# A change to a kernel

A Trainium2 kernel in raw Bass. Each change is traced through the code before it is run; then its result is given, and at the end why.

## The inputs

From the reference program:

~~~python
D_MODEL = 1024
BATCH = 1
SEQ = 256
DEPTH = 2
GRID_W = 64
CTX_LEN = 256
BLOCK = 128
EPS = 1e-6
ROPE_THETA = 10000.0
A_HEADS = 8
A_KV_HEADS = 2
A_HEAD_DIM = 128
A_Q = A_HEADS * A_HEAD_DIM
A_KV = A_KV_HEADS * A_HEAD_DIM
B_WIDTH = 512
B_CONV = 31
EVEN_IN = A_Q + 2 * A_KV + 2 * B_WIDTH
EVEN_OUT = A_Q + B_WIDTH
C_HEADS = 16
C_KV_HEADS = 2
C_HEAD_DIM = 64
C_WINDOW = 128
C_Q = C_HEADS * C_HEAD_DIM
C_KV = C_KV_HEADS * C_HEAD_DIM
D_INNER = 1024
D_HEAD_DIM = 64
D_HEADS = D_INNER // D_HEAD_DIM
D_STATE = 128
D_GROUPS = 2
D_CONV = 5
D_CHUNK = 128
D_XBC = D_INNER + 2 * D_GROUPS * D_STATE
ODD_CTX_LO = C_Q
ODD_CTX_HI = C_Q + 2 * C_KV + D_XBC + 2 * D_HEADS
ODD_IN = ODD_CTX_HI + D_INNER
ODD_OUT = C_Q + D_INNER
FFN_HIDDEN = -(-8 * D_MODEL // (3 * 256)) * 256
kernel_name = 'hybrid_prefix_diffusion_trunk'
~~~

## The kernel

This version passes the check below. Parts that the changes do not touch are left out, as marked.

~~~python
import math
from contextlib import ExitStack
import numpy as np
import concourse.bass as bass
from concourse import mybir
F32 = mybir.dt.float32
F32R = mybir.dt.float32r
ALU = mybir.AluOpType
ACT = mybir.ActivationFunctionType
AX = mybir.AxisListType
P = 128
D = 1024
KD = D // P
LAT = 256
CTX = 256
T = LAT + CTX
TT = T // P
LT = LAT // P
DEPTH = 2
EPS = 1e-6
GRID_W = 64
# ... lines 22 to 24 left out
BT = B_WIDTH // P
C_HEADS, C_HD, C_WINDOW = 16, 64, 128
S_HEADS, S_HD, S_STATE, S_GROUPS, S_CONV = 16, 64, 128, 2, 5
# ... lines 28 to 35 left out
CONST_COLS = {}
# ... lines 37 to 41 left out
        CONST_COLS[name] = (at, n)
        at += n
    return at
CONST_N = _const_layout()
def _rope(head_dim):
    rows = LAT // GRID_W
    row = np.repeat(np.arange(rows), GRID_W).astype(np.float32)
    col = np.tile(np.arange(GRID_W), rows).astype(np.float32)
# ... lines 50 to 92 left out
DWW = 240
VEC_N = 364
SH1, SC1, G1, SH2, SC2, G2 = 0, 8, 16, 24, 32, 40
class Chain:
    def __init__(self, eng, sem):
        self.eng, self.sem, self.n = eng, sem, 0
# ... lines 99 to 102 left out
    def need(self, count):
        self.eng.wait_ge(self.sem, count)
# ... lines 105 to 108 left out
def build_trunk(nc, a, out):
    with ExitStack() as ctx:
# ... lines 111 to 118 left out
        def region(size):
            start = place[0]
            place[0] += (size + 31) // 32 * 32
            assert place[0] <= base + room, (place[0], base + room)
            return start
        def view(name, shape, offset, dtype=F32):
            return nc.alloc_sbuf_tensor_at(name, [P] + list(shape), dtype, offset=offset)
        r_x, r_h, r_big = region(KD * T * 4), region(2 * KD * T * 4), region(2 * 12 * T * 4)
        r_raw, r_split = region(RAW_SLOTS * 8192), region(4 * 8192)
        r_const, r_misc = region(CONST_N * 4), region(29632)
        X = view("X", [KD, T], r_x)
        Hhi = view("Hhi", [KD, T], r_h, F32R)
        Hlo = view("Hlo", [KD, T], r_h + KD * T * 4, F32R)
        hid_hi = view("hid_hi", [12, T], r_big, F32R)
        hid_lo = view("hid_lo", [12, T], r_big + 12 * T * 4, F32R)
# ... lines 134 to 136 left out
        w_hi = view("w_hi", [2, 2048], r_split, F32R)
        w_lo = view("w_lo", [2, 2048], r_split + 16384, F32R)
        const = view("const", [CONST_N], r_const)
        modc = view("modc", [512], region(2048))
        vec = view("vec", [VEC_N], region(VEC_N * 4))
# ... lines 142 to 184 left out
        dts = view("dts", [8, TT * 32], r_misc + 24576)
        dt_, da = dts[:, 6, :], dts[:, 7, :]
        XB = view("XB", [XBC_T, 2, LAT + S_CONV - 1], r_big)
        r_xc = r_big + 24960
        XC = view("XC", [10, T], r_xc)
        Cc = view("Cc", [S_GROUPS, LAT], r_xc + 10 * T * 4)
        HF = view("HF", [2, KD, T], r_h)
        XS = [HF[:, t // 2, 4 * (t % 2):4 * (t % 2) + 4, LAT:T] for t in range(TT)]
        XDT = [[HF[:, c, 4 * d:4 * d + 4, 0:LAT] for d in range(2)] for c in range(LT)]
        state = view("state", [4, 2, 512], r_big)
        Btok = view("Btok", [TT, S_GROUPS * S_STATE], r_big + 12288)
        XW = view("XW", [2, S_INNER], r_big + 16384)
        Cd = view("Cd", [4, 512], r_big + 16384)
        Dcol = view("Dcol", [KD], region(32))
# ... lines 199 to 212 stand in the diff
        f_gate = view("f_gate", [2, T], r_misc)
        f_h = view("f_h", [2, T], r_misc + 4096)
        otile = view("otile", [LT, D], r_h)
        def cst(name, lo=0, hi=None, p0=0, p1=P):
            s, n = CONST_COLS[name]
            return const[p0:p1, s + lo:s + (n if hi is None else hi)]
        acc = psum("acc", [P, 4, 512])
        pmod = psum("pmod", [P, 512])
        p5 = psum("p5", [P, 512])
# ... lines 222 to 227 left out
        def s(name):
            if name not in S:
                S[name] = sem(name)
            return S[name]
        raw_loaded = [s(f"raw_loaded{i}") for i in range(RAW_SLOTS)]
        hi_split, lo_split, block_done = s("hi_split"), s("lo_split"), s("block_done")
# ... lines 234 to 251 left out
        for n, (_, src, col) in enumerate(blocksA):
# ... lines 253 to 261 left out
        NW = lambda: sum(i[0] == "w" for i in stream)
# ... lines 263 to 274 left out
        stream += [("w", src, 0, KD, col, 32 if kind == "dt" else BC) for kind, src, col in blocksC]
        C_OUT = NW()
# ... lines 277 to 279 left out
            stream += [("mod", 1, j, k) for k in range(KD)]
        stream += od_out_blocks[1:]
# ... lines 282 to 288 stand in the diff
        w_index = {r: n for n, r in enumerate(w_raw)}
        m_index = {r: n for n, r in enumerate(m_raw)}
# ... lines 291 to 305 left out
        def small_rows(eng, part):
            for slot, r0, n, src in VECTORS[part::2]:
                eng.dma_start(vrow[r0:r0 + n, slot, :], src).then_inc(s("small_loaded"), 16)
# ... lines 309 to 313 left out
        def _(sp):
            for t in range(0, TT, LT):
                src = (a["x"] if t < LT else a["ctx"])[0]
                sp.dma_start(xin[:, t:t + LT, :], src.rearrange("(t p) d -> p t d", p=P)).then_inc(s("x_loaded"), 16)
# ... lines 318 to 326 left out
            def load(r):
                item = stream[r]
                free(r)
                if item[0] == "mod":
                    _, l, j, k = item
# ... lines 332 to 334 left out
                else:
                    _, src, k0, kt, col, cols = item
# ... lines 337 to 360 left out
            for r in range(FF[0][0]):
                if r == KD + 2:
                    first = sum(CONST_COLS["spread"])
                    sp.dma_start(const[:, first:], a["const"][:, first:]).then_inc(s("tables_loaded"), 16)
# ... lines 365 to 376 left out
            for half in range(2):
                for c in range(LT):
                    sp.wait_ge(*((s("out_first"), c + 1) if half == 0 else (s(f"out_ready{c}"), 1)))
                    cols = slice(512 * half, 512 * half + 512)
                    sp.dma_start(out[0, c * P:(c + 1) * P, cols], otile[:, c, cols]).then_inc(s("out_stored"), 16)
            sp.wait_ge(s("out_stored"), 16 * 2 * LT)
        def splitters(eng, kind):
            def split(w, it=None):
# ... lines 385 to 387 left out
                if kind == "hi":
                    eng.wait_ge(raw_loaded[r % RAW_SLOTS], at(16 * (r // RAW_SLOTS + 1), it, 16))
                    if w >= 2:
                        eng.wait_ge(block_done, at(w - 1, it, 4))
                    nc.scalar.activation(w_hi[:, w % 2, 0:n], raw[:, r % RAW_SLOTS, 0:n], ACT.Copy).then_inc(hi_split, 1)
                else:
                    eng.wait_ge(hi_split, at(w + 1, it, 4))
                    nc.vector.tensor_tensor(w_lo[:, w % 2, 0:n], raw[:, r % RAW_SLOTS, 0:n],
                                            w_hi[:, w % 2, 0:n].bitcast(F32), ALU.subtract).then_inc(lo_split, 1)
            return split
        def conv_C(i):
            if i < 10:
                return (XC[:, i, :].rearrange("p (s t) -> p s t", s=2), lambda tap: XB[:, i, :, tap:tap + LAT])
            return Cc[:, i - 10, :], lambda tap: XB[:, i, 0, tap:tap + LAT]
        XS_BANK = (p5, pmod, p5, pmod, p7, p5, pmod, p7)
# ... lines 403 to 414 stand in the diff
            return vec[:, CVW + XBC_T * tap + i:CVW + XBC_T * tap + i + 1]
        reads = {"act": 0, "dve": 0}
        A_READS, C_READS = [], []
        for kind, _, _ in blocksA:
# ... lines 419 to 434 left out
        for kind, _, _ in blocksC:
# ... lines 436 to 442 left out
        def _(pool):
            step = Chain(pool, s("pool_step"))
            nc.gpsimd.memset(U[:, :, :, :], 0.0).then_inc(s("pads_A"), 1)
            def norm_lo(n, t):
                for f in range(KD):
# ... lines 448 to 452 left out
                    nc.gpsimd.tensor_tensor(Hlo[:, f, 0:t], n_h[:, f % 4, 0:t], Hhi[:, f, 0:t].bitcast(F32),
                                            ALU.subtract).then_inc(s("h_lo"), 1)
# ... lines 455 to 458 left out
            def conv_A(o, i, first, bias):
                y = o.rearrange("p (s t) -> p s t", s=2)
                for tap in range(first, B_CONV):
                    col = DWW + tap * BT + i
# ... lines 463 to 477 left out
            for i in range(8, XBC_T):
# ... lines 479 to 482 left out
                for tap in range(1, S_CONV):
                    step(nc.gpsimd.tensor_scalar(z, src(tap), cvw(tap, i), 0.0, ALU.mult, ALU.add))
                    ins = nc.gpsimd.tensor_tensor(o, o, z, ALU.add)
                    if tap < S_CONV - 1:
# ... lines 487 to 507 stand in the diff
            step = Chain(act, s("act_step"))
            split = splitters(act, "hi")
            A = nc.scalar.activation
            first = sum(CONST_COLS["spread"])
            act.dma_start(const[:, 0:first], a["const"][:, 0:first]).then_inc(s("const_loaded"), 16)
# ... lines 513 to 517 left out
            def square(n, f, t, updates=0):
# ... lines 519 to 522 left out
                A(n_sq[:, f % 2, 0:t], X[:, f, 0:t], ACT.Square).then_inc(s("sq_ready"), 1)
            for f in range(1, KD, 2):
                act.wait_ge(s("xT_done"), f + 1)
                A(X[:, f, :], acc[:, f % 4, :], ACT.Copy).then_inc(s("xT_act"), 1)
# ... lines 527 to 535 left out
            def norm(n, t, block):
                root(n, t)
                split(block)
                for f in range(KD):
                    act.wait_ge(s("h_ready"), KD * n + f + 1)
                    A(Hhi[:, f, 0:t], n_h[:, f % 4, 0:t], ACT.Copy).then_inc(s("h_hi"), 1)
            root(0, T)
            split(0)
            for f in range(KD):
                act.wait_ge(s("h_ready"), f + 1)
                A(Hhi[:, f, :], n_h[:, f % 4, :], ACT.Copy).then_inc(s("h_hi"), 1)
            nk = 0
            for n, (kind, _, _) in enumerate(blocksA):
                split(n + 1)
                lo = 2 * (n % 2)
                if kind in ("g", "k", "q"):
                    act.wait_ge(block_done, n + 1)
                if kind == "g":
                    A(sgate[:, 2 * n:2 * n + 2, :], acc[:, lo:lo + 2, :], ACT.Sigmoid).then_inc(read_act, 1)
# ... lines 555 to 564 left out
                if nk == 2 and kind == "q":
                    act.wait_ge(s("aux_done"), 1)
                    for h in range(A_KV):
                        A(krt[:, h, :], (p5, p7)[h][:, :], ACT.Sqrt, scale=1.0 / A_HD, bias=epsc[:, 0:1])\
                            .then_inc(s("krt_ready"), 1)
# ... lines 570 to 572 left out
            def attention(layer, units, O_hi, tile_units, pr, prT, nk_of, qcol, at_end, sink=None, between=None):
                n0 = layer * 32
                def out_hi(tile):
                    act.wait_ge(s("pv_done"), n0 + tile_units * (tile + 1))
                    w = tile_units * P if layer == 0 else LAT
                    A(O_hi[:, tile, 0:w], po[tile % 2][:, 0:w], ACT.Copy).then_inc(s("o_hi"), 1)
                def exp(u):
# ... lines 580 to 586 left out
                    if sink is not None:
                        A(sm[:, u % 3, 3:4], sink(u), ACT.Exp, bias=sm[:, u % 3, 1:2]).then_inc(s("sink_done"), 1)
# ... lines 589 to 637 left out
            def ffn(l, t):
                w = FF[l][1]
                for half, nt in enumerate(HALF):
# ... lines 641 to 645 left out
                    def up(w, q, it, pair, per, hcol):
                        split(w + q + 2, it)
                        act.wait_ge(read_dve, at(FFN_READS[l][2 * half]["dve"] + pair + 1, it, per))
                        A(hcol, f_h[:, :, 0:t], ACT.Copy).then_inc(s("hid_hi_done"), 1)
# ... lines 650 to 679 left out
            def xs_copy(k):
                act.wait_ge(s("xsT_done"), k + 1)
                A(xs_half(k), XS_BANK[k][:, :].rearrange("p (b n) -> p b n", b=2), ACT.Copy).then_inc(s("xs_act"), 1)
            for n, (kind, _, _) in enumerate(blocksC):
# ... lines 684 to 686 left out
                if n == 4:
# ... lines 688 to 691 left out
                    A(dts[:, 2, 0:32], ALOG, ACT.Exp).then_inc(s("spexp_ready"), 1)
# ... lines 693 to 703 left out
                act.wait_ge(block_done, w + n + 1)
                if kind == "x":
# ... lines 706 to 716 left out
                    else:
                        A(XB[:, 10:12, 0, 2:2 + LAT], acc[:, lo:lo + 2, 0:LAT], ACT.Copy).then_inc(read_act, 1)
                elif kind == "dt":
                    A(dtT[0:32, :], acc[0:32, lo, :], ACT.Copy).then_inc(read_act, 1)
                elif kind == "kv":
                    step(A(sqK, acc[:, lo, :].rearrange("p (s t) -> p s t", s=2), ACT.Square))
                    step(A(Kc[:, :], acc[:, lo, :], ACT.Copy, scale=vec[:, CKG:CKG + 1]))
                    A(vT[:, :], acc[:, lo + 1, :], ACT.Copy).then_inc(read_act, 1)
                elif kind == "q":
                    if nq >= 2:
                        act.wait_ge(s("aux_done"), 5 + nq)
                    step(A(sqQ[nq % 2], acc[:, lo:lo + 2, 0:LAT], ACT.Square))
                    A(Q[:, 2 * nq:2 * nq + 2, :], acc[:, lo:lo + 2, 0:LAT], ACT.Copy, scale=vec[:, CQG:CQG + 1])\
                        .then_inc(read_act, 1)
                    if nq == 0:
                        act.wait_ge(s("aux_done"), 6)
                        A(kroot, p5[:, :].rearrange("p (s t) -> p s t", s=2), ACT.Sqrt, scale=1.0 / C_HD, bias=epsc[:, 0:1])\
                            .then_inc(s("krt_ready"), 1)
                        act.wait_ge(s("vT_done"), 1)
# ... lines 736 to 743 stand in the diff
                    f = 2 * (n - 12)
                    A(Z[:, f:f + 2, :], acc[:, lo:lo + 2, 0:LAT], ACT.Silu).then_inc(read_act, 1)
            for k in range(4):
                act.wait_ge(s("xw_used"), (2, 2, 5, 5)[k])
                A(state[:, k // 2 * 2, k % 2, :], stbank[k // 2 * 4 + k % 2], ACT.Copy).then_inc(s("state_act"), 1)
            act.wait_ge(s("xw_used"), 6)
            def square_y(b):
                for f in (2 * b, 2 * b + 1):
                    act.wait_ge(s("yg_ready"), f + 1)
# ... lines 753 to 764 stand in the diff
            act.wait_ge(s("qsc_copied"), 1)
            A(qsc[:, 0:LT, :], qsc[:, 0:LT, :], ACT.Sqrt, scale=1.0 / C_HD, bias=epsc[:, 0:1]).then_inc(s("qsc_root"), 1)
            act.wait_ge(s("ssy_mm"), KD)
            A(yrs[:, :], pmod[:, 0:LAT], ACT.Sqrt, scale=1.0 / S_INNER, bias=epsc[:, 0:1]).then_inc(s("yrt_ready"), 1)
            def gated_hi(u):
                if 2 <= u < 2 + KD:
                    act.wait_ge(s("yn_C"), u - 1)
                    A(mixC_hi[:, 8 + u - 2, :], yN[:, u % 2, :], ACT.Copy).then_inc(s("mixC_hi_done"), 1)
# ... lines 773 to 779 left out
            act.wait_ge(s("oT_done1"), 4 * LT)
            A(otile[:, 1, 512:1024], OUT_BANK[1][1][:, :], ACT.Copy).then_inc(s("out_ready1"), 1)
        @block.vector
        def _(dve):
# ... lines 784 to 790 left out
            for f in range(0, KD, 2):
                dve.wait_ge(s("xT_done"), f + 1)
                V_.tensor_copy(X[:, f, :], acc[:, f % 4, :]).then_inc(s("xT_dve"), 1)
            GROUPS = [(l, j) for l in range(DEPTH) for j in range(3)]
            def mod_copy(n):
                dve.wait_ge(mod_used, KD * (n + 1))
                V_.tensor_copy(modc[:, :], pmod[:, :]).then_inc(s("modc_ready"), 1)
# ... lines 798 to 865 left out
            def conv_taps(n):
                for _ in range(min(n, len(taps))):
# ... lines 868 to 877 left out
                    else:
                        col = vec[:, DWW + tap * BT + i:DWW + tap * BT + i + 1]
# ... lines 880 to 932 left out
            def attention(layer, O_hi, O_lo, pr, nk_of, qcol, at_end, sink=None, between=None):
# ... lines 934 to 964 left out
                def out_lo(tile):
                    dve.wait_ge(s("o_hi"), 8 * layer + tile + 1)
                    w = T if layer == 0 else LAT
                    V_.tensor_tensor(O_lo[:, tile, 0:w], po[tile % 2][:, 0:w], O_hi[:, tile, 0:w].bitcast(F32),
                                     ALU.subtract).then_inc(s("o_lo"), 1)
# ... lines 970 to 991 left out
            def conv_norm():
# ... lines 993 to 997 left out
                for n, i in enumerate(CONV_ORDER):
                    dve.wait_ge(s("mixA_hi"), n + 1)
                    V_.tensor_tensor(hid_lo[:, 8 + i, :], yz[:, i % 2, :], hid_hi[:, 8 + i, :].bitcast(F32),
                                     ALU.subtract).then_inc(s("mixA_lo"), 1)
            attention(0, hid_hi, hid_lo, prob, lambda u: (0, 4) if u % 4 < 2 else (2, 2),
                      lambda u: qsc[:, u % 4, u // 4:u // 4 + 1], conv_norm, between=conv_centre)
            def update(l, g0, pair, m, t, it=None):
                for i in range(2):
                    for v in range(t // LAT):
# ... lines 1007 to 1012 left out
                        ins = V_.scalar_tensor_tensor(out=xs, in0=acc[:, 2 * pair + i, cols], scalar=gt, in1=xs,
                                                      op0=ALU.mult, op1=ALU.add)
                ins.then_inc(read_dve, 1)
            def out_projection(w, l, t, first=0):
                for n, (pair, _) in enumerate(OUT_ORDER[l]):
                    if n >= first:
                        split(w + n + 1)
                    if n in (2, 3, 5, 7):
                        dve.wait_ge(block_done, w + n + 1)
                        update(l, G1, pair % 2, 2 * pair, t)
# ... lines 1023 to 1028 stand in the diff
                for half, nt in enumerate(HALF):
                    R = FFN_READS[l][2 * half]
                    def up(w, q, it, pair, per, hi, lo):
                        split(w + q + 1, it)
                        dve.wait_ge(block_done, at(w + q + 1, it, 4))
                        dve.wait_ge(read_act, at(R["act"] + pair + 1, it, per))
                        V_.tensor_tensor(f_h[:, :, 0:t], acc[:, 2:4, 0:t], f_gate[:, :, 0:t], ALU.mult)\
# ... lines 1036 to 1038 left out
                        V_.tensor_tensor(lo, f_h[:, :, 0:t], hi.bitcast(F32), ALU.subtract).then_inc(s("hid_lo_done"), 1)
# ... lines 1040 to 1051 left out
                    if half == 0:
                        with dve.Fori(0, 2) as it:
                            for q in range(4):
                                split(w + q + 2, it)
                                if q % 2:
                                    dve.wait_ge(block_done, at(w + q + 1, it, 4))
                                    update(l, G2, q // 2, 2 * (q // 2), t, it)
                    else:
                        for q in range(8):
                            if q and (l == 0 or q < 7):
                                split(w + q + 1)
                            if q % 2:
                                dve.wait_ge(block_done, w + q + 1)
                                update(l, G2, (q // 2) % 2, 2 * (q // 2), t)
                            if l == 1 and q == 6:
                                dve.wait_ge(s("oT_done0"), 4 * LT)
# ... lines 1068 to 1072 left out
            def softplus():
# ... lines 1074 to 1086 left out
                V_.scalar_tensor_tensor(out=by_tile(da), in0=by_tile(dt_), scalar=-1.0,
                                        in1=dts[:, 2, 0:32].unsqueeze(1).to_broadcast([P, TT, 32]), op0=ALU.mult,
                                        op1=ALU.mult).then_inc(s("da_ready"), 1)
# ... lines 1090 to 1096 stand in the diff
            def btok_copy(k):
                dve.wait_ge(s("bT_done"), k + 1)
                t = XS_TILES[2 * k]
                V_.tensor_copy(Btok[:, t:t + 2, :], (p6, p5)[k][:, :].rearrange("p (t n) -> p t n", t=2))\
                    .then_inc(s("btok_ready"), 1)
            def xw(n):
                t = SRC[n][0]
# ... lines 1104 to 1110 left out
                V_.tensor_tensor(XW[:, n % 2, :].rearrange("p (b h n) -> p b h n", b=4, h=4), by_head(XS[t]),
                                 head_cols(DW[:, n, :]), ALU.mult).then_inc(s("xw_ready"), 1)
            norm(2, T)
            w = C_IN
            for n, (kind, _, _) in enumerate(blocksC):
                split(w + n + 1)
                if n == 13:
                    dve.wait_ge(s("aux_done"), 10)
                    V_.tensor_copy(qrowC, p7[0:16, 0:LAT]).then_inc(s("qrow_ready"), 1)
# ... lines 1120 to 1138 left out
                if n == 3:
                    dve.wait_ge(s("dtT_done"), 1)
                    dve.wait_ge(s("rows_loaded"), 64)
                    V_.tensor_tensor(dts[:, 0, :].rearrange("p (t h) -> p t h", t=TT),
                                     p7[:, 0:TT * 32].rearrange("p (t h) -> p t h", t=TT),
                                     DTB.unsqueeze(1).to_broadcast([P, TT, 32]), ALU.add).then_inc(s("dt_ready"), 1)
                if n == 6:
                    softplus()
                if n == 8:
                    dve.wait_ge(s("aux_done"), 6)
                    rope(Kc[:, 0:LAT], p6[:, 0:LAT], modc[:, 0:LAT], cst("cosC"), cst("sinC"))
                    dve.wait_ge(s("krt_ready"), 3)
# ... lines 1151 to 1158 left out
                if n in (1, 3, 4, 5):
# ... lines 1160 to 1162 left out
                    for tap in range(S_CONV):
                        for i in (2 * j, 2 * j + 1):
# ... lines 1165 to 1170 left out
                                                              op0=ALU.mult, op1=ALU.add)
                            if tap == S_CONV - 1:
# ... lines 1173 to 1178 stand in the diff
                    rope(Q[:, 2 * nq:2 * nq + 2, :], p6[:, :].rearrange("p (s t) -> p s t", s=2), ropeC, both(cst("cosC")),
                         both(cst("sinC")))
# ... lines 1181 to 1190 stand in the diff
            def join(k, used):
                dve.wait_ge(s("state_act"), 2 * k)
                dve.wait_ge(s("xw_used"), used)
# ... lines 1194 to 1200 stand in the diff
                ins.then_inc(s("state_dve"), 1)
            xw(2)
# ... lines 1203 to 1206 left out
            join(1, 3)
            xw(5)
# ... lines 1209 to 1224 stand in the diff
                for i in range(2):
                    f = 2 * b + i
                    y = XC[:, f, 0:LAT]
# ... lines 1228 to 1247 stand in the diff
            dve.wait_ge(s("qsc_root"), 2)
            step(V_.reciprocal(qsc[:, 0:LT, :], qsc[:, 0:LT, :]))
            step(V_.tensor_scalar(qsc[:, 0:LT, :], qsc[:, 0:LT, :], C_HD ** -0.5, None, ALU.mult))
            def gated_norm(u):
# ... lines 1252 to 1254 left out
                if 3 <= u < 3 + KD:
                    f = u - 3
                    dve.wait_ge(s("mixC_hi_done"), f + 1)
                    V_.tensor_tensor(mixC_lo[:, 8 + f, :], yN[:, f % 2, :], mixC_hi[:, 8 + f, :].bitcast(F32),
                                     ALU.subtract).then_inc(s("mixC_lo_done"), 1)
# ... lines 1260 to 1273 left out
            dve.wait_ge(s("oT_done1"), 4 * LT)
            V_.tensor_copy(otile[:, 0, 512:1024], OUT_BANK[1][0][:, :]).then_inc(s("out_ready0"), 1)
        @block.tensor
        def _(pe):
            mm = nc.tensor.matmul
            ident = cst("ident")
            def T_(o, x, n=P):
                return nc.tensor.transpose(o, x, cst("ident", 0, n, 0, n))
# ... lines 1282 to 1493 left out
            def out_turn(half):
                for b in range(4):
# ... lines 1496 to 1498 left out
                    for c in range(LT):
                        T_(OUT_BANK[half][c][:, b * P:(b + 1) * P], X[:, f, c * P:(c + 1) * P])\
                            .then_inc(s(f"oT_done{half}"), 1)
            def ffn(l, t):
                w = FF[l][1]
                hid = sum(HALF) // 2 * l
                for half, nt in enumerate(HALF):
# ... lines 1506 to 1508 left out
                    def up_or_gate(w, q, it, pair, per):
# ... lines 1510 to 1513 left out
                        product([acc[:, 2 * side + m, 0:t] for m in range(2)], w_h, w_l, H(t), KD,
                                ready=stream_in(2 * l + 1) if half == 0 and q == 0 else None).then_inc(block_done, 1)
# ... lines 1516 to 1526 left out
                    def ffn_out(w, q, it, per, pair_use):
# ... lines 1528 to 1535 left out
                        product([acc[:, q // 2 % 2 * 2 + m, 0:t] for m in range(2)], w_h, w_l,
                                lambda j: (hid_hi[:, kt * (q % 2) + j, 0:t], hid_lo[:, kt * (q % 2) + j, 0:t]),
                                kt, first=(q % 2 == 0), last=(q % 2 == 1)).then_inc(block_done, 1)
# ... lines 1539 to 1551 left out
            def auxC(m):
                if m == 0:
                    pe.wait_ge(read_act, C_READS[7][1])
                    mm(p5[:, :], cst("pair"), sqK, start=True, stop=True)
                    mm(p6[:, 0:LAT], cst("rotC"), Kc[:, 0:LAT], start=True, stop=True).then_inc(s("aux_done"), 1)
# ... lines 1557 to 1573 left out
            def b_turn(k):
                pe.wait_ge(s("xc_ready"), XBC_T)
                for b in range(4):
# ... lines 1577 to 1582 stand in the diff
                lo = 2 * (n % 2)
                if n >= 2:
                    who, count = C_READS[n - 2]
# ... lines 1586 to 1588 left out
                if kind == "dt":
                    for k in range(KD):
                        xh, xl = H(T)(k)
                        for p_, (wt, xt) in enumerate(((w_h, xh), (w_h, xl), (w_l, xh))):
# ... lines 1593 to 1598 left out
                ins.then_inc(block_done, 1)
# ... lines 1600 to 1608 left out
                if n == 8:
                    for t in range(TT):
                        ins = T_(pmod[:, t * P:(t + 1) * P], vT[:, t * P:(t + 1) * P])
                    ins.then_inc(s("vT_done"), 1)
                if n == 9:
                    pe.wait_ge(s("da_ready"), 1)
                    pe.wait_ge(s("v_ready"), 1)
                    da_of = lambda t, d: dts[:, 7, 32 * t + 16 * d:32 * t + 16 * d + 16]
                    for k, parts in enumerate(CUM):
# ... lines 1618 to 1626 stand in the diff
                if n == 13:
                    pe.wait_ge(s("qrow_ready"), 2)
                    pe.wait_ge(s("rope_done"), 10)
                    for t in range(LT):
                        ins = T_(p6[:, 16 * t:16 * t + 16], qrowC[:, t * P:(t + 1) * P], 16)
# ... lines 1632 to 1645 left out
                    b_turn(0)
            pe.wait_ge(s("xs_act"), 3)
            b_turn(1)
            pe.wait_ge(s("xs_dve"), 4)
            for n in range(4):
                c, g = n // 2, n % 2
                ins = mm(pmod[:, n * P:(n + 1) * P], XC[:, 8 + g, c * P:(c + 1) * P], Cc[:, g, c * P:(c + 1) * P],
                         start=True, stop=True)
            ins.then_inc(s("cb_mm"), 1)
            pe.wait_ge(read_act, after_C_in["act"])
            pe.wait_ge(read_dve, after_C_in["dve"])
            pe.wait_ge(s("btok_ready"), 2)
            for n, (t, k, first, last) in enumerate(((2, 0, 1, 0), (3, 0, 0, 1), (0, 1, 1, 1), (2, 2, 1, 0), (3, 2, 0, 1),
# ... lines 1659 to 1708 stand in the diff
            pe.wait_ge(s("k2_ready"), 1)
            pe.wait_ge(s("yg_ready"), KD)
            pe.wait_ge(s("cexp_ready"), 16)
            def scoresC(u):
                tile, t, e = u // 4, (u // 2) % 2, u % 2
                rows_ = slice(64 * e, 64 * e + 64)
                mm(sbank[u % 3], Q[rows_, tile, t * P:(t + 1) * P], K2[rows_, tile // 4, :], start=True, stop=False,
                   skip_group_check=True)
                o = 1 - t
                return mm(sbank[u % 3][:, o * P:(o + 1) * P], ident, cst("mask", t * P, (t + 1) * P), start=False,
                          stop=True, skip_group_check=True)
            attention(1, lambda u: (0, 4), scoresC, lambda u, j: Vc[:, j, (u // 16) * C_HD:(u // 16 + 1) * C_HD], probC,
                      probTC, lambda u: po[(u // 4) % 2][64 * (u % 2):64 * (u % 2) + 64,
                                                       ((u // 2) % 2) * P:((u // 2) % 2 + 1) * P])
            for n in range(1, 8):
# ... lines 1724 to 1737 stand in the diff
POOL_TAPS = 21
CONV_DVE = (BT - 1) * B_CONV - (B_CONV - POOL_TAPS) + 1
OUT_ORDER = ([(0, 0), (1, 0), (0, 1), (1, 1), (2, 0), (2, 1), (3, 0), (3, 1)],
             [(0, 1), (1, 1), (0, 0), (1, 0), (2, 1), (2, 0), (3, 1), (3, 0)])
CONV_ORDER = (2, 3, 0, 1)
MOD_STEPS = ({**{u: u for u in range(8)}, **{u: u - 2 for u in range(10, 18)}},
             {16 * g + u: 8 * g + k for g in range(2) for k, u in enumerate((1, 2, 4, 6, 8, 10, 12, 13))})
# ... lines 1745 to 1761 left out
~~~

## The check

Each version is built for the chip and then run in the instruction-level simulator with its race detector on. The run must end, and the outputs must be finite and agree with the reference within bounds. A version can fail by a data race, a semaphore race, a deadlock, NaN or inf, wrong values, a read of memory that it has not written, or a refusal by the build. The simulator fills memory that was never written with NaN and refuses most reads of bytes that still belong to an earlier tile.

## Change 1, to the kernel above

~~~diff
--- before.py
+++ after.py
@@ -199,14 +199,16 @@
         ysq = view("ysq", [2, LAT], r_misc + 24576 + 512)
         yrs = view("yrs", [LAT], r_h + 26624)
         yN = view("yN", [2, LAT], r_h + 27648)
-        EX = view("EX", [12, 16], r_xc + 22528)
-        PL = view("PL", [4, 16], r_xc + 22528 + 768)
-        DW = view("DW", [6, 16], r_xc + 22528 + 1024)
-        CB = X[:, :, LAT:LAT + P]
+        EX = view("EX", [8, 16], r_xc + 22528)
+        DW = view("DW", [6, 16], r_xc + 22528 + 512)
+        sel = view("sel", [2, 32], r_misc + 28672, F32R)
+        acsR = view("acsR", [KD, T], r_x, F32R)
+        acs = acsR[0:64, 4:8, LAT + P:T]
+        CB = X[:, 0:4, LAT:T]
         sqQ = [X[:, 2 * i:2 * i + 2, LAT:T] for i in range(2)]
         sqK = X[:, 4:6, LAT:T]
         kroot = X[:, 6:8, LAT:T]
-        qrowC = X[0:16, 4, LAT:T]
+        qrowC = X[0:16, 0, LAT:T]
         ropeC = modc[:, :].rearrange("p (s t) -> p s t", s=2)
         probC = view("probC", [3, T], r_h + 16384)
         probTC = view("probTC", [2, T], r_h + 22528)
@@ -282,7 +284,6 @@
         add_ffn(1)
         A_OUT = len(blocksA)
         idle = (C_OUT + 1) % 2 * 8192
-        rx = view("rx", [4, 512], r_split + idle)
         seg = view("seg", [4, 512], r_split + 16384 + idle)
         w_raw = [r for r, i in enumerate(stream) if i[0] == "w"]
         m_raw = [r for r, i in enumerate(stream) if i[0] == "mod"]
@@ -403,12 +404,12 @@
         ROT_BANK = (p6, p5)
         OUT_BANK = ((p5, p6), (p7, pmod))
         RB = (p5, p6, p7)
+        by_head2 = lambda x: x.rearrange("p (e t) -> p e t", e=2)
         def xs_half(k):
             return XS[XS_TILES[k // 2]][:, 2 * (k % 2):2 * (k % 2) + 2, :]
         def decayed_C(eng, k):
-            b, c, _ = SEG[k]
-            cv = Cd[:, k % 4, :].rearrange("p (h i) -> p h i", h=4)
-            return eng.tensor_tensor(cv, cv, Cc[:, b // 2, c * P:(c + 1) * P].unsqueeze(1).to_broadcast([P, 4, P]), ALU.mult)
+            cv = by_head2(Cd[:, k % 4, :])
+            return eng.tensor_tensor(cv, cv, Cc[:, k // 8, :].unsqueeze(1).to_broadcast([P, 2, LAT]), ALU.mult)
         def x_block(j):
             return j + (j > 0)
         def cvw(tap, i):
@@ -487,21 +488,9 @@
                         step(ins)
                 ins.then_inc(s("conv_C_pool"), 1)
                 pool.wait_ge(s("conv_C_pool"), i - 7)
-            pool.wait_ge(block_done, C_OUT)
-            pool.wait_ge(s("da_ready"), 1)
-            for k, (b, c, d) in enumerate(SEG):
-                if k >= 4:
-                    pool.wait_ge(s("R_mm"), k - 3)
-                at_ = 32 * c + 16 * d + 4 * b
-                nc.gpsimd.tensor_tensor(rx[:, k % 4, :].rearrange("p (h i) -> p h i", h=4),
-                                        cst(("upto", "from")[d]).unsqueeze(1).to_broadcast([P, 4, P]),
-                                        dts[:, 7, at_:at_ + 4].unsqueeze(2).to_broadcast([P, 4, P]), ALU.mult)\
-                    .then_inc(s("rx_ready"), 1)
-                if k >= 4 and k % 2:
-                    pool.wait_ge(s("cexp_ready"), k - 3)
-                    decayed_C(nc.gpsimd, k - 4).then_inc(s("cd_pool"), 1)
-            pool.wait_ge(s("cexp_ready"), 14)
-            decayed_C(nc.gpsimd, 13).then_inc(s("cd_pool"), 1)
+            for k in range(1, 16, 2):
+                pool.wait_ge(s("cexp_ready"), k + 1)
+                decayed_C(nc.gpsimd, k).then_inc(s("cd_pool"), 1)
             norm_lo(3, LAT)
         @block.scalar
         def _(act):
@@ -736,8 +725,8 @@
                         A(Vc[:, :, :], pmod[:, :].rearrange("p (t n) -> p t n", t=TT), ACT.Copy).then_inc(s("v_ready"), 1)
                     if nq == 2:
                         act.wait_ge(s("cum_mm"), 1)
-                        step(A(PL[:, :, :], pmod[:, 64:128].rearrange("p (n h) -> p n h", n=4), ACT.Copy))
-                        A(EX[:, :, :], pmod[:, 0:192].rearrange("p (n h) -> p n h", n=12), ACT.Exp)\
+                        A(acs, p5[0:64, :].rearrange("p (n i) -> p n i", n=4), ACT.Copy).then_inc(s("acs_hi"), 1)
+                        A(EX[:, :, :], pmod[:, 0:128].rearrange("p (n h) -> p n h", n=8), ACT.Exp)\
                             .then_inc(s("ex_ready"), 1)
                     nq += 1
                 elif kind == "z":
@@ -753,12 +742,19 @@
                     if f >= 2:
                         act.wait_ge(s("ssy_mm"), f - 1)
                     A(ysq[:, f % 2, :], XC[:, f, 0:LAT], ACT.Square).then_inc(s("ysq_ready"), 1)
-            for k in range(16):
-                act.wait_ge(s("seg_ready"), k + 1)
-                A(seg[:, k % 4, :], seg[:, k % 4, :], ACT.Exp).then_inc(s("decay_ready"), 1)
+            def start_decay(k):
+                act.wait_ge(s("R_mm"), k + 1)
                 if k >= 4:
                     act.wait_ge(s("inter_mm"), k - 3)
                 A(Cd[:, k % 4, :], RB[k % 3][:, :], ACT.Exp).then_inc(s("cexp_ready"), 1)
+            start_decay(0)
+            for k in range(16):
+                if k + 1 < 16:
+                    start_decay(k + 1)
+                act.wait_ge(s("seg_mm"), k + 1)
+                if k >= 4:
+                    act.wait_ge(s("intra_mm"), k - 3)
+                A(seg[:, k % 4, :], RB[k % 3][:, :], ACT.Exp).then_inc(s("decay_ready"), 1)
                 if k % 4 == 1 and k > 4:
                     square_y(k // 4 - 1)
             square_y(3)
@@ -1023,6 +1019,11 @@
             out_projection(A_OUT, 0, T, 1)
             norm(1, T)
             split(FF[0][1] + 1)
+            for q in range(2):
+                rows_ = slice(32 * q, 32 * q + 32)
+                for n, sign in enumerate((1.0, -1.0)):
+                    V_.tensor_scalar(sel[rows_, n, :], cst("ident", 32 * q, 32 * q + 32, 32 * q, 32 * q + 32), sign, None,
+                                     ALU.mult).then_inc(s("sel_ready"), 1)
             def ffn(l, t):
                 w = FF[l][1]
                 hid = sum(HALF) // 2 * l
@@ -1090,7 +1091,7 @@
             dt_of = lambda t, d: dts[:, 6, 32 * t + 16 * d:32 * t + 16 * d + 16]
             by_head = lambda x: x.rearrange("p b (h n) -> p b h n", n=S_HD)
             head_cols = lambda x: x.rearrange("p (b h) -> p b h", b=4).unsqueeze(3).to_broadcast([P, 4, 4, S_HD])
-            SRC = ((2, 0, 0), (3, 0, 1), (0, 0, 10), (2, 1, 2), (3, 1, 3), (1, 1, 11))
+            SRC = ((2, 0, 0), (3, 0, 1), (0, 0, 6), (2, 1, 2), (3, 1, 3), (1, 1, 7))
             def xs_copy(k):
                 dve.wait_ge(s("xsT_done"), k + 1)
                 V_.tensor_copy(xs_half(k), XS_BANK[k][:, :].rearrange("p (b n) -> p b n", b=2)).then_inc(s("xs_dve"), 1)
@@ -1173,6 +1174,10 @@
                                 ins.then_inc(s("conv_C_dve"), 1)
                             else:
                                 step(ins)
+                if n == 11:
+                    dve.wait_ge(s("acs_hi"), 1)
+                    V_.tensor_tensor(acs[32:64, :, :], p5[32:64, :].rearrange("p (n i) -> p n i", n=4),
+                                     acs[32:64, :, :].bitcast(F32), ALU.subtract).then_inc(s("acs_ready"), 1)
                 if 9 <= n <= 12:
                     nq = n - 9
                     dve.wait_ge(s("aux_done"), 7 + nq)
@@ -1181,10 +1186,11 @@
             dve.wait_ge(s("bT_done"), 2)
             btok_copy(1)
             dve.wait_ge(s("cb_mm"), 1)
-            pcb = pmod[:, :].rearrange("p (n i) -> p n i", n=4)
             for d, tri in ((0, "upto"), (1, "from")):
-                V_.tensor_tensor(CB[:, 4 * d:4 * d + 4, :], pcb, cst(tri).unsqueeze(1).to_broadcast([P, 4, P]),
-                                 ALU.mult).then_inc(s("cb_ready"), 1)
+                for c in range(LT):
+                    V_.tensor_tensor(CB[:, 2 * d:2 * d + 2, c * P:(c + 1) * P],
+                                     pmod[:, c * LAT:(c + 1) * LAT].rearrange("p (g i) -> p g i", g=2),
+                                     cst(tri).unsqueeze(1).to_broadcast([P, 2, P]), ALU.mult).then_inc(s("cb_ready"), 1)
             def xdt(c, d):
                 V_.tensor_tensor(by_head(XDT[c][d]), by_head(XS[c]), head_cols(dt_of(c, d)), ALU.mult)\
                     .then_inc(s("xdt_ready"), 1)
@@ -1194,7 +1200,7 @@
                 to, frm = state[:, 2 * k - 1, :, :], state[:, 2 * k - 2, :, :]
                 step(V_.tensor_tensor(to.rearrange("p g (h n) -> p (g h) n", n=S_HD),
                                       frm.rearrange("p g (h n) -> p (g h) n", n=S_HD),
-                                      EX[:, 7 + k, :].unsqueeze(2).to_broadcast([P, S_HEADS, S_HD]), ALU.mult))
+                                      EX[:, 3 + k, :].unsqueeze(2).to_broadcast([P, S_HEADS, S_HD]), ALU.mult))
                 for g in range(2):
                     ins = V_.tensor_tensor(state[:, 2 * k - 1, g, :], state[:, 2 * k - 1, g, :],
                                            stbank[4 * k - 2 + g], ALU.add)
@@ -1209,16 +1215,6 @@
             xdt(1, 1)
             xdt(0, 1)
             join(2, 6)
-            def segments(k):
-                b, c, d = SEG[k]
-                dve.wait_ge(s("R_mm"), k + 1)
-                if k >= 4:
-                    dve.wait_ge(s("intra_mm"), k - 3)
-                for h in range(4):
-                    col = PL[:, 2 * d + c, 4 * b + h:4 * b + h + 1]
-                    ins = V_.tensor_scalar(seg[:, k % 4, h * P:(h + 1) * P], RB[k % 3][:, h * P:(h + 1) * P], col, 0.0,
-                                           ALU.subtract, ALU.min)
-                ins.then_inc(s("seg_ready"), 1)
             def gate_y(b):
                 dve.wait_ge(s("intra_mm"), 4 * b + 4)
                 dve.wait_ge(s("inter_mm"), 4 * b + 4)
@@ -1228,20 +1224,16 @@
                     step(V_.scalar_tensor_tensor(out=y, in0=y, scalar=Dcol[:, f:f + 1],
                                                  in1=acc[:, b, i * LAT:(i + 1) * LAT], op0=ALU.mult, op1=ALU.add))
                     V_.tensor_tensor(y, y, Z[:, f, :], ALU.mult).then_inc(s("yg_ready"), 1)
-            segments(0)
-            segments(1)
             for k in range(16):
-                b, c, d = SEG[k]
-                heads4 = lambda x: x.rearrange("p (h i) -> p h i", h=4)
+                q, d = k // 2, k % 2
                 dve.wait_ge(s("decay_ready"), k + 1)
-                sv = heads4(seg[:, k % 4, :])
-                V_.tensor_tensor(sv, sv, CB[:, 4 * d + 2 * c + b // 2, :].unsqueeze(1).to_broadcast([P, 4, P]), ALU.mult)\
+                sv = by_head2(seg[:, k % 4, :])
+                cb = CB[:, 2 * d + q // 4, :].unsqueeze(1).to_broadcast([P, 2, LAT])
+                V_.scalar_tensor_tensor(out=sv, in0=sv, scalar=1.0, in1=cb, op0=ALU.min, op1=ALU.mult)\
                     .then_inc(s("m_ready"), 1)
-                if k % 2 == 0 or k == 15:
+                if k % 2 == 0:
                     dve.wait_ge(s("cexp_ready"), k + 1)
                     decayed_C(V_, k).then_inc(s("cd_dve"), 1)
-                if k + 2 < 16:
-                    segments(k + 2)
                 if k % 4 == 0 and k:
                     gate_y(k // 4 - 1)
             gate_y(3)
@@ -1577,6 +1569,8 @@
                     t, g = XS_TILES[2 * k] + b // 2, b % 2
                     ins = T_((p6, p5)[k][:, b * P:(b + 1) * P], XC[:, 8 + g, t * P:(t + 1) * P])
                 ins.then_inc(s("bT_done"), 1)
+            up_at, _ = CONST_COLS["upto"]
+            both_ways = const[:, up_at:up_at + 2 * P]
             w = C_IN
             pe.wait_ge(read_dve, FFN_READS[0][3]["dve"] + 4)
             for n, (kind, _, _) in enumerate(blocksC):
@@ -1618,9 +1612,14 @@
                         for i, (tri, t, d) in enumerate(parts):
                             ins = mm(pmod[:, 16 * k:16 * k + 16], cst(tri), da_of(t, d), start=(i == 0),
                                      stop=(i == len(parts) - 1))
+                    pe.wait_ge(s("krt_ready"), 3)
+                    for t in range(LT):
+                        for half in range(2):
+                            ins = mm(p5[32 * half:32 * half + 32, t * LAT:(t + 1) * LAT], dts[:, 7, 32 * t:32 * t + 32],
+                                     both_ways, start=True, stop=True)
                     ins.then_inc(s("cum_mm"), 1)
                 if n == 12:
-                    pe.wait_ge(s("krt_ready"), 3)
+                    pe.wait_ge(s("acs_ready"), 1)
                     pe.wait_ge(s("ex_ready"), 1)
                     xs_turn(0)
                     xs_turn(1)
@@ -1659,50 +1658,70 @@
                                                      (1, 3, 1, 1))):
                 pe.wait_ge(s("xw_ready"), n + 1)
                 if n == 5:
-                    pe.wait_ge(s("cb_ready"), 2)
+                    pe.wait_ge(s("cb_ready"), 4)
                     pe.wait_ge(s("xs_act"), 4)
                 for g in range(2):
                     ins = mm(stbank[2 * k + g], Btok[:, t, g * P:(g + 1) * P], XW[:, n % 2, g * 512:(g + 1) * 512],
                              start=bool(first), stop=bool(last))
                 ins.then_inc(s("xw_used"), 1)
             def decays(k):
+                q, d = k // 2, k % 2
                 if k >= 3:
-                    pe.wait_ge(s("cexp_ready"), k - 2)
-                pe.wait_ge(s("rx_ready"), k + 1)
-                mm(RB[k % 3][:, :], cst("ones"), rx[:, k % 4, :], start=True, stop=True).then_inc(s("R_mm"), 1)
+                    pe.wait_ge(s("decay_ready"), k - 2)
+                for e in range(2):
+                    r = 16 * d + 2 * q + e
+                    ins = mm(RB[k % 3][:, e * LAT:(e + 1) * LAT].rearrange("p (c i) -> p c i", c=LT), sel[0:64, 0, r:r + 1].to_broadcast([64, P]), acs[:, d:4:2, :],
+                             start=(e == 0), stop=False, skip_group_check=True)
+                ins.then_inc(s("R_mm"), 1)
+            def segments(k):
+                q, d = k // 2, k % 2
+                pe.wait_ge(s("cexp_ready"), k + 1)
+                r = 16 * d + 2 * q
+                rb = RB[k % 3][:, :].rearrange("p (h c i) -> p h c i", h=2, c=LT)
+                for c in range(LT):
+                    ins = mm(rb[:, :, c, :], acs[:, 2 * c + d, :],
+                             sel[0:64, 1, r:r + 2].unsqueeze(2).to_broadcast([64, 2, P]), start=False, stop=(c == 1),
+                             skip_group_check=True)
+                ins.then_inc(s("seg_mm"), 1)
             def sum_y(b):
                 for f in (2 * b, 2 * b + 1):
                     pe.wait_ge(s("ysq_ready"), f + 1)
                     mm(pmod[:, 0:LAT], cst("ones"), ysq[:, f % 2, :], start=(f == 0), stop=(f == KD - 1))\
                         .then_inc(s("ssy_mm"), 1)
+            pe.wait_ge(s("sel_ready"), 4)
             pe.wait_ge(s("state_act"), 4)
             decays(0)
             decays(1)
-            pe.wait_ge(s("state_dve"), 2)
-            decays(2)
+            segments(0)
             for k in range(16):
-                b, c, d = SEG[k]
-                if k < 4:
-                    pe.wait_ge(s("xdt_ready"), k + 1)
-                st = SEG_STATE[(c, d)]
-                outs = [acc[64 * (h % 2):64 * (h % 2) + 64, b, h // 2 * LAT + c * P:h // 2 * LAT + (c + 1) * P]
-                        for h in range(4)]
+                q, d = k // 2, k % 2
+                if k + 1 < 16:
+                    segments(k + 1)
+                if k and k + 2 < 16:
+                    decays(k + 2)
+                if k < 2:
+                    pe.wait_ge(s("xdt_ready"), 2 * k + 2)
+                outs = [(c, e, acc[64 * e:64 * e + 64, q // 2, q % 2 * LAT + c * P:q % 2 * LAT + (c + 1) * P])
+                        for c in range(LT) for e in range(2)]
                 pe.wait_ge(s("m_ready"), k + 1)
-                for h in range(4):
-                    ins = mm(outs[h], XDT[c][d][:, b, h * S_HD:(h + 1) * S_HD], seg[:, k % 4, h * P:(h + 1) * P],
-                             start=(k % 4 == 0 and h < 2), stop=False, skip_group_check=True)
+                if k == 0:
+                    pe.wait_ge(s("state_dve"), 1)
+                for c, e, o in outs:
+                    at_ = (2 * (q % 2) + e) * S_HD
+                    ins = mm(o, XDT[c][d][:, q // 2, at_:at_ + S_HD], seg[:, k % 4, (2 * e + c) * P:(2 * e + c + 1) * P],
+                             start=(k % 4 == 0 and c == 0), stop=False, skip_group_check=True)
                 ins.then_inc(s("intra_mm"), 1)
-                if k % 2 and k < 15:
-                    pe.wait_ge(s("cd_pool"), k // 2 + 1)
-                else:
-                    pe.wait_ge(s("cd_dve"), (k + 1) // 2 + 1)
-                for h in range(4):
-                    hh = 4 * (b % 2) + h
-                    ins = mm(outs[h], state[:, st, b // 2, hh * S_HD:(hh + 1) * S_HD], Cd[:, k % 4, h * P:(h + 1) * P],
-                             start=False, stop=(k % 4 == 3), skip_group_check=True)
+                if k == 0:
+                    pe.wait_ge(s("state_dve"), 2)
+                pe.wait_ge(s("cd_pool") if k % 2 else s("cd_dve"), k // 2 + 1)
+                for c, e, o in outs:
+                    at_ = (2 * (q % 4) + e) * S_HD
+                    ins = mm(o, state[:, SEG_STATE[(c, d)], q // 4, at_:at_ + S_HD],
+                             Cd[:, k % 4, (2 * e + c) * P:(2 * e + c + 1) * P], start=False, stop=(k % 4 == 3),
+                             skip_group_check=True)
                 ins.then_inc(s("inter_mm"), 1)
-                if k + 3 < 16:
-                    decays(k + 3)
+                if k == 0:
+                    decays(2)
                 if k % 4 == 2 and k > 4:
                     sum_y(k // 4 - 1)
             sum_y(3)
@@ -1724,14 +1743,11 @@
                 out_block(1, n)
             ffn(1, LAT)
             out_turn(1)
-SEG = [(b, c, d) for b in range(4) for c, d in ((0, 0), (1, 0), (1, 1), (0, 1))]
 SEG_STATE = {(0, 0): 0, (1, 0): 1, (1, 1): 2, (0, 1): 3}
 XS_TILES = (2, 3, 0, 1)
 CUM = [
     (("after", 2, 0), ("ones", 3, 0)), (("after", 3, 0),),
     (("before", 2, 1),), (("before", 3, 1), ("ones", 2, 1)),
-    (("upto", 0, 0),), (("upto", 1, 0),),
-    (("from", 0, 1),), (("from", 1, 1),),
     (("ones", 0, 0),), (("ones", 1, 1),),
     (("after", 0, 0),), (("before", 1, 1),),
 ]
~~~

### Trace

1. Hunks in order.
- Views: EX goes to 8 rows, PL is dropped, DW moves. `sel` is at r_misc+28672, and `acs` is rows 0:64 of X chunks 4..7, columns 384..511. CB is X chunks 0..3, columns 256..511. qrowC moves to chunk 0.
- `rx` is dropped; `by_head2` is added and `decayed_C` works per head pair.
- Pool: the rx loop goes; decayed_C runs for odd k.
- ACT: acs copy, EX of 128 columns, a new decay/segment exp loop.
- DVE: four sel writes, the acs low part, four CB writes, EX row 3+k, SRC rows 6 and 7, min after exp.
- PE: `both_ways`, cumulative matmuls into p5, a new `decays`/`segments` pipeline over RB, new head order.
- SEG and two CUM pairs are removed.

2. Spaces. dts is 8·128·4 = 4096 bytes from 24576, ending at 28672, where sel begins. sel is 256 bytes and ends at 28928, inside 29632. Whether a hidden view shares those bytes is in left-out lines. EX is 512 bytes, so DW at +512 abuts it; DW ends at r_xc+22528+896, relative to r_big 48384, below 49152.

3. CUM indices. The new list is 0..3 context, 4 and 5 `ones`, 6 `after 0`, 7 `before 1`. SRC uses 0,1,6,2,3,7; join(1) uses 3+1=4 and join(2) uses 5. Rows 6, 7, 4 and 5 were each 4 higher before (10, 11, 8, 9), so all agree.

4. Does acs overwrite live kroot or sqK? ACT waits `aux_done` 6 before writing kroot, so sqK has been read. acs is written at n=10 after `block_done` w+11. That block needs lo_split of weight w+10, which DVE issues in `split(w + n + 1)` at n=9, behind its printed n=8 wait on `krt_ready` 3. VectorE is strict FIFO. The exact kroot read lines are left out but follow that n=8 wait.

5. qrowC now lies on sqQ[0]. DVE writes it after `aux_done` 10, the last q's aux, so the squares are consumed. CB overwrites qrowC after `cb_mm`, which PE issues after the n=13 transposes; matmuls complete in program order.

6. p5. PE waits `krt_ready` 3 before writing p5[0:64], so ACT's kroot read is over. Output columns t·256+d·128 make n=2t+d in acs. Each `start=True` clears bits, not data, per the Trainium skill's PSUM page, so t=0 values survive t=1. ACT copies, DVE subtracts rows 32:64 (one PSUM input, one SBUF) and `acs_ready` gates PE at n=12 before xs_turn(0) reuses p5. `both_ways` needs "from" placed right after "upto"; that layout is left out.

7. Does the n=9..12 handshake hang? PE n=9 needs ACT n=8; ACT n=10 needs PE n=9; DVE n=11 needs ACT n=10; PE n=12 needs DVE n=11. The weight split for block 12 is issued at the start of DVE n=11. No cycle.

8. Values. `decays(k)`: sel row r=16d+2q+e picks hi row r and lo row 32+r; acs[:, d:4:2] gives chunks 0 and 1 of direction d. The result is R at (e,c,i). `segments` adds −acs[j] with sel[...,1,r:r+2] over [64,2,128] into (h,c,i), giving R_i − R_j. Both parts are in K=64, so nearly fp32 precision remains. Seg and Cd slices `(2 * e + c) * P` match.

9. Flags. e=0 starts and clears the bank; e=1 has bits clear and overwrites; segments accumulate on set bits. ACT's read between them is ordered by `R_mm` and `cexp_ready`, and on the chip a synchronised mid-group read is allowed.

10. Pipeline by hand. PE: decays 0, 1; segments(0) on cexp 1. k=0: segments(1) on cexp 2, m_ready 1, intra, cd_dve 1, inter, decays(2). ACT: cexp 1, cexp 2, decay_ready 1, then waits R_mm 3, which needs m_ready 1 and cd_dve 1. k=1: segments(2) on cexp 3, decays(3) on decay_ready 1. k=7: segments(8) on cexp 9, given by ACT k=7 after R_mm 9, which is decays(8) at PE k=6. k=14: segments(15) on cexp 16, from ACT k=14 after R_mm 16, decays(15) at PE k=13. k=15 has neither. No cycle.

11. RB reuse: decays(k) waits decay_ready k−2, the last read of RB by k−3. Cd reuse waits inter_mm k−3 and seg reuse intra_mm k−3. After k=15, scoresC waits `yg_ready` KD, which DVE gives only after decay_ready 16, so the changed last reader is covered.

12. Stats reuse. decays(2) writes RB[2]=p7 after state_dve 2. Intra k=0 touches acc bank 0 after state_act 4 and state_dve 1; the pending join(2) reads stbank 6 and 7. The n=5 waits for cb_ready and xs_act suggest pmod and p7, though the definition is left out.

13. acc flags: k%4==0, c==0 starts for e=0 (quadrants 0,1) and e=1 (quadrants 2,3). Later columns find clear bits and overwrite; d=1 accumulates. Bank k//4 completes at k%4==3, matching gate_y's counts of 4b+4.

14. CB columns: pmod n=2c+g lies at c·256+g·128, written to CB[2d+g, c]. Reading 2d+q//4 is right. cb_ready 4 matches four increments. xdt_ready 2 then 4 fits if the first two xdt are direction 0; those lines are left out, but the printed tail is (1,1), (0,1).

15. Does exp overflow? The clamp at 0 was before exp; now masked entries have positive exponents, summing up to 127 steps of |da|. If one exceeds about 88, exp gives +inf; `ALU.min` with 1.0 makes it 1 and CB's zero makes 0, so NaN cannot form. A mere intermediate inf depends on input sizes not printed. Unmasked entries are at most about 1.

16. Operands. sel and acs are both F32R and written as F32R. Stationary and moving broadcasts use step 0; the Trainium skill does not say they are barred. Every output fits one bank.

17. Weighing: no certain fault. The riskiest access is acs over kroot, closed by lo_split of w+10; the riskiest value is exp before min, closed by the min unless intermediate inf is rejected. A pass is forecast.

Verdict before the run: it passes the check (chance of passing: 69 in 100).

### Result

The version produced NaN or inf.

~~~text
NonfiniteError: dt.float32@p5_set:[[512, 128], [1, 512]]_acted has 6040 nonfinite elements, 9.21630859375%
~~~

## Trying a fix

Step 15 found this fault: its intermediate inf is the message's 6040 nonfinite elements, 9.2% of the 128 by 512 ACT result on `p5`, which is `RB[0]`. `ALU.min` comes too late. The repair must bound the argument before Exp; ACT can do so without moving work back to DVE.

~~~diff
--- before.py
+++ after.py
@@ -755,5 +755,7 @@
                 if k >= 4:
                     act.wait_ge(s("intra_mm"), k - 3)
-                A(seg[:, k % 4, :], RB[k % 3][:, :], ACT.Exp).then_inc(s("decay_ready"), 1)
+                A(seg[:, k % 4, :], RB[k % 3][:, :], ACT.Relu, scale=-1.0).then_inc(s("seg_ready"), 1)
+                act.wait_ge(s("seg_ready"), k + 1)
+                A(seg[:, k % 4, :], seg[:, k % 4, :], ACT.Exp, scale=-1.0).then_inc(s("decay_ready"), 1)
                 if k % 4 == 1 and k > 4:
                     square_y(k // 4 - 1)
~~~

Relu of the negated difference is max(-x, 0), so Exp with scale -1 sees min(x, 0) and never exceeds about 1. The `seg_ready` wait orders the in-place read, and `decay_ready` still follows the last `RB` read. The new wait is only for ScalarE's own Relu issued just before it, and no other engine gains a wait, so no cycle is added. The risks left are a fault in rows or views that this inf hid, and the support for Relu; both weigh less than the cure. Chance of passing: 80 in 100.

The patched version passed the check.

The run confirms that clamping before Exp clears the failure; the patched version was not run on a chip. It cures the fault, because Relu bounds the argument itself. It adds sixteen activations on ScalarE, and each Exp of `seg` waits on its own Relu. The later `op0=ALU.min` with 1.0 now has next to nothing left to clamp and could be dropped, which no run tested.

## Why change 1 failed

The check counts "NaN or inf" against a version, and here it raised on ScalarE's own result, so a clamp in the next instruction comes too late. Before the change, `ALU.subtract, ALU.min` with 0.0 bounded each argument before `ACT.Exp`. On a chip (not run), min with 1.0 and a zero in CB should leave 0, so likely only the checker objects.

The trace in hindsight. Step 15 went wrong in its conclusion. It found the moved clamp and the sum of up to 127 steps, and wrote "exp gives +inf", but closed on `ALU.min` making it 1. It treated an intermediate inf as harmless or dependent on unseen input sizes, although a later instruction cannot undo a result already rejected.

The printed code gave the warning. The removed lines clamped before `ACT.Exp`, and nothing in the new code bounds R_i − R_j above before ScalarE reads it. Nothing printed bounded the sum below 88 either, so the step should have stayed open.

Step 17 repeated the error: it called the value closed by the min "unless intermediate inf is rejected" and forecast a pass, and the run rejects that inf. The byte ends of step 2, the CUM rows of step 3 and the RB reuse of step 11 hold; the patched version keeps all three.

To carry over. When a change moves a clamp from before an exponential to after it, bound the raw argument for masked elements too, and count an inf in the intermediate as a failure where the check covers values on the way.
